# A change to a kernel

A Trainium2 kernel in raw Bass. Each change is traced through the code before it is run; then its result is given, and at the end why.

## The inputs

From the reference program:

~~~python
D_MODEL = 1024
BATCH = 1
SEQ = 256
DEPTH = 2
GRID_W = 64
CTX_LEN = 256
N_MIXERS = 3
HEAD_DIM = 64
ROPE_BASE = 10000.0
ROPE_PAIRS_PER_AXIS = HEAD_DIM // 4
Q_BLOCK = 128
NORM_EPS = 1e-6
NEG_INF = -1e30
DIFF_HEADS = D_MODEL // (2 * HEAD_DIM)
NA_HEADS = D_MODEL // HEAD_DIM
NA_KH_MAX = 8
NA_KW = 16
SWA_HEADS = D_MODEL // HEAD_DIM
SWA_KV_HEADS = SWA_HEADS // 4
SWA_WINDOW = 128
D_FF = 2816
CONV_W = 3
N_LAYERS_A = (DEPTH + N_MIXERS - 1) // N_MIXERS
N_LAYERS_B = (DEPTH + N_MIXERS - 2) // N_MIXERS
N_LAYERS_C = (DEPTH + N_MIXERS - 3) // N_MIXERS
N_BRANCH = 4
BRANCH_WIDTH = D_MODEL // N_BRANCH
NSA_HEADS = BRANCH_WIDTH // HEAD_DIM
NSA_CMP_LEN = 32
NSA_CMP_STRIDE = 16
NSA_CMP_HIDDEN = 2 * HEAD_DIM
NSA_SEL_LEN = 64
NSA_N_SEL = 16
NSA_WINDOW = 512
NSA_FORCE_BONUS = 1.0e4
POOL_WINDOWS = (2, 4, 8, 16)
POOL_GROUP = BRANCH_WIDTH // len(POOL_WINDOWS)
CONV_WIDTH = 3
FOX_HEADS = BRANCH_WIDTH // HEAD_DIM
ROPE_THETA = 500000.0
ROPE_DIM = HEAD_DIM // 4
def setup_inputs(seed=0):
    out = dict(first_inputs(seed))
    for name, value in second_inputs(seed + 1).items():
        if name != "x":
            out[name + "_2"] = value
    return out
def setup_inputs(seed=0):
    import zlib
    import numpy as np
    out = dict(_drawn_inputs(seed))
    spreads = {}
    factors = {'cmp_pos_2': 4.752, 'cmp_b1_2': 23.454, 'cmp_b2_2': 8.0}
    for name, (base, spread) in spreads.items():
        noise = np.random.default_rng([zlib.crc32(name.encode()), seed]).standard_normal(out[name].shape)
        drawn = base * np.exp(spread * noise) if base else spread * noise
        out[name] = __import__('jax').numpy.asarray(drawn.astype(out[name].dtype))
    for name, factor in factors.items():
        out[name] = (out[name] * factor).astype(out[name].dtype)
    return out
~~~

## The kernel

This version passes the check below. Parts that the changes do not touch are left out, as marked.

~~~python
from contextlib import ExitStack
import concourse.bass as bass
import numpy as np
from concourse import mybir
F32 = mybir.dt.float32
F32R = mybir.dt.float32r
U32 = mybir.dt.uint32
ALU = mybir.AluOpType
ACT = mybir.ActivationFunctionType
AX = mybir.AxisListType.X
P = 128
D = 1024
DT = 8
# ... lines 14 to 242 left out
NORM_T = {0: 512, 1: 512, 2: 512, 3: 256, 5: 256, 6: 256, 7: 256}
# ... lines 244 to 263 left out
def bass_two_block_decoder(nc, wstream, first, small, consts, late, rpb, xin, out):
    ctx = ExitStack()
    with ctx:
# ... lines 267 to 500 left out
        def act_square(e, n, m):
            if n == 0:
                e.wait_ge(d_x[m // 4], 16)
            else:
# ... lines 505 to 507 left out
                else:
                    before = [a for a in NORM_T if a < n][-1]
                    wait_sq_taken(e, before, DT - 2 + m)
# ... lines 511 to 600 left out
        def act_norm(e, n, m, free):
            H, base = NORM_T[n] // 256, split_base(n)
            if m == 0 and free:
                e.wait_ge(gemm, free)
            if n == 0:
                e.wait_ge(f_par, m + 1)
            elif m == 0 and n < 4:
                e.wait_ge(ada_par, ada_done(n // 2, 0 if n % 2 == 0 else 3))
            for v, a, z in halves(n):
                e.wait_ge(n_scaled, base + m * H + v + 1)
                if n >= 4:
                    e.activation(NH[:, m, a:z], TMP[:, m % 3, a:z], ACT.Copy).then_inc(n_hi, 1)
                    continue
                e.activation(NH[:, m, a:z], TMP[:, m % 3, a:z], ACT.Identity,
                             bias=norm_shift(n, m, v)).then_inc(n_hi, 1)
                if m % 2:
                    e.wait_ge(n_hi, base + m * H + v + 1)
                    e.activation(TMP[:, m % 3, a:z], TMP[:, m % 3, a:z], ACT.Identity,
                                 bias=norm_shift(n, m, v)).then_inc(n_shift, 1)
        def dve_norm_lo(e, n, m):
            H, base = NORM_T[n] // 256, split_base(n)
            for v, a, z in halves(n):
                e.wait_ge(n_hi, base + m * H + v + 1)
                if n < 4:
                    e.scalar_tensor_tensor(out=NL[:, m, a:z], in0=TMP[:, m % 3, a:z], scalar=norm_shift(n, m, v),
                                           in1=NH[:, m, a:z].bitcast(F32), op0=ALU.add,
                                           op1=ALU.subtract).then_inc(n_lo_v, 1)
                else:
                    e.tensor_tensor(NL[:, m, a:z], TMP[:, m % 3, a:z], NH[:, m, a:z].bitcast(F32),
                                    ALU.subtract).then_inc(n_lo_v, 1)
# ... lines 631 to 638 left out
        def dve_norm(e, n):
            dve_scale(e, n, 0)
            for m in range(DT):
                if m + 1 < DT:
                    dve_scale(e, n, m + 1)
                if m % 2 == 0:
                    dve_norm_lo(e, n, m)
# ... lines 646 to 2063 left out
            act_out(e, l)
        def dve_layer(e, l):
            dve_head(e, l)
            lo_compress_up(e, l, False)
            dve_gates(e, l, 1)
            dve_compress_sum(e, l)
            dve_causal_max(e, l, 0)
            dve_gates(e, l, 2)
            dve_causal_r(e, l, 0)
            dve_compress_down(e, l)
            dve_causal_max(e, l, 1)
            dve_gates(e, l, 0)
            dve_causal_r(e, l, 1)
            dve_causal_max(e, l, 2)
            dve_gates(e, l, 3)
            dve_causal_r(e, l, 2)
            dve_causal_max(e, l, 3)
            lo_prep(e, l, "pool", False)
            dve_causal_r(e, l, 3)
            dve_causal_out(e, l, 0)
            dve_causal_max(e, l, 4)
            lo_prep(e, l, "conv_x", False)
            dve_pool_sums(e, l)
            dve_causal_r(e, l, 4)
            dve_causal_out(e, l, 1)
            dve_causal_max(e, l, 5)
            lo_prep(e, l, "conv_b", False)
            dve_pool_means(e, l)
            dve_causal_r(e, l, 5)
            dve_causal_out(e, l, 2)
            dve_cmp_soft(e, l, 0)
            lo_prep(e, l, "conv_c", False)
            dve_cmp_weigh(e, l, 0)
            dve_conv_u(e, l)
            dve_causal_out(e, l, 3)
            dve_cmp_soft(e, l, 1)
            lo_merge(e, l, 0, 0, False)
            dve_pool_out(e, l)
            dve_cmp_weigh(e, l, 1)
            dve_gated_lo(e, l, 1, POOLED)
            dve_causal_out(e, l, 4)
            lo_merge(e, l, 0, 1, False)
            dve_conv_taps(e, l, 0)
            dve_cmp_out(e, l, 0)
            dve_causal_out(e, l, 5)
            lo_merge(e, l, 0, 2, False)
            dve_conv_taps(e, l, 1)
            dve_conv_gate(e, l)
            dve_cmp_out(e, l, 1)
            lo_merge(e, l, 0, 3, False)
            dve_gated_lo(e, l, 2, CONV_Y)
            for j in range(4):
                lo_merge(e, l, 1, j, False)
            dve_branch(e, l, 0)
            dve_branch(e, l, 1)
            dve_turn_nsa(e, l)
            for j in range(4):
                lo_merge(e, l, 2, j, False)
            dve_turn_fox(e, l)
            dve_branch(e, l, 2)
            for j in range(4):
                lo_merge(e, l, 3, j, False)
            dve_branch(e, l, 3)
            dve_out(e, l)
        def pool_layer(e, l):
            pool_head(e, l)
            lo_compress_up(e, l, True)
            for i in GATE_ORDER:
                lo_prep(e, l, f"g{i}", True)
            pool_pooling(e, l)
            pool_conv_in(e, l)
            for n in range(2):
                for j in range(4):
                    lo_merge(e, l, n, j, True)
            pool_branch(e, l, 0)
            pool_branch(e, l, 1)
            for j in range(4):
                lo_merge(e, l, 2, j, True)
            pool_branch(e, l, 2)
            for j in range(4):
# ... lines 2144 to 2152 stand in the diff
            pe_wait_norm(e, 0, k)
            for j in range(2):
                mm = mm3(e, bank[qk_slot(u) + j][:, :], wh[:, k, P * j:P * j + P], wl[:, k, P * j:P * j + P],
                         NH[:, k, :], NL[:, k, :], k == 0, k == DT - 1)
                if k == DT - 1:
                    mm.then_inc(gemm, 1)
        def pe_start(e):
            e.wait_ge(c_zero, 2)
            for m in range(DT):
# ... lines 2162 to 2177 stand in the diff
            e.wait_ge(d_small, 16)
            e.wait_ge(c_zero, 3)
            e.activation(CB[:, :, 0:2].rearrange("p k v -> p v k"),
                         small_at("c", 0, 16).rearrange("p (v k) -> p v k", v=2), ACT.Silu).then_inc(c_silu, 1)
            e.wait_ge(lam_v, 4)
            e.activation(LAMV[:, 4:6], LAMV[:, 2:4], ACT.Exp).then_inc(lam_exp, 1)
            split_hi(e, 0)
            for j in range(DT):
                act_first_row(e, j)
                if j:
                    act_norm(e, 0, j - 1, 0)
                if j in (1, 3):
                    split_hi(e, (j + 1) // 2)
            act_norm(e, 0, DT - 1, 0)
        def dve_start(e):
            e.memset(ONES[:, 0:1], 1.0).then_inc(c_zero, 1)
            e.memset(ONES[:, 1:2], -0.5).then_inc(c_zero, 1)
            for m in range(1, DT, 2):
                dve_square(e, m)
            e.memset(CB[:, :, :], 0.0).then_inc(c_zero, 1)
            e.wait_ge(d_small, 16)
            lamv = lambda a: SMALL[:, SM["lam"] + a:SM["lam"] + a + 64]
            for j in range(2):
                t = TMP[:, 8, 64 * j:64 * j + 64]
                e.tensor_tensor(t, lamv(128 * j), lamv(128 * j + 64), ALU.mult).then_inc(lam_v, 1)
                e.wait_ge(lam_v, 2 * j + 1)
                e.tensor_reduce(LAMV[:, 2 + j:3 + j], t, AX, ALU.add, negate=False).then_inc(lam_v, 1)
            dve_mean(e, 0)
            split_lo(e, 0, False)
            for j in range(DT):
                dve_first(e, j)
                dve_scale(e, 0, j)
                if j % 2 == 1:
                    dve_norm_lo(e, 0, j - 1)
                if j in (1, 3):
                    split_lo(e, (j + 1) // 2, False)
            e.wait_ge(lam_exp, 1)
            e.tensor_tensor(LAMV[:, 6:7], LAMV[:, 5:6], LAMV[:, 4:5], ALU.subtract).then_inc(lam_v, 1)
            e.wait_ge(lam_v, 5)
            e.tensor_scalar(LAMV[:, 0:1], LAMV[:, 6:7], -LAM_INIT, None, ALU.add).then_inc(lam_v, 1)
            e.tensor_scalar(LAMV[:, 1:2], small_at("subln", 0), 1.0 - LAM_INIT, None, ALU.mult).then_inc(lam_v, 1)
        def pool_start(e):
            pool_rsqrt(e, 0)
            split_lo(e, 0, True)
            pool_norm_lo(e, 0, 1)
            split_lo(e, 1, True)
            pool_norm_lo(e, 0, 3)
            split_lo(e, 2, True)
            pool_norm_lo(e, 0, 5)
            pool_norm_lo(e, 0, 7)
        NORM_FREE = {0: 0, 1: product(("wo", 0, 3), 1), 2: product(("up", 0, 21), 1), 3: product(("wo", 1, 3)),
                     5: product(("up", 1, 21)), 6: product(("out", 0, 3))}
        def pe_finish(e, n):
            pe_rs_rows(e, n)
        def act_finish(e, n):
            act_norm_all(e, n)
        def act_norm_all(e, n):
            for m in range(DT):
                act_norm(e, n, m, NORM_FREE[n])
        def dve_finish(e, n):
            dve_mean(e, n)
            dve_norm(e, n)
        def pool_finish(e, n):
            pool_rsqrt(e, n)
            pool_norm(e, n)
        block = ctx.enter_context(nc.Block())
        @block.sync
        def _(e):
            for a in range(2):
                e.dma_start(X[:, 4 * a:4 * a + 4, :], xin[:, 4 * a:4 * a + 4, :]).then_inc(d_x[a], 16)
            e.dma_start(SMALL[:, :], small).then_inc(d_small, 16)
            e.dma_start(CONST[:, :], consts).then_inc(d_const, 16)
            for v, js in enumerate(((0, 1), (2, 3), (4, 5, 6, 7))):
                load_unit(e, v)
                for j in js:
                    load_first(e, j)
            for v in range(3, NU):
                load_unit(e, v)
            for m in range(DT):
                e.wait_ge(x_res, X_BASE[8] + m + 1)
                e.dma_start(out[:, m, :], X[:, m, 0:256]).then_inc(d_out, 16)
            e.wait_ge(d_out, 16 * DT)
        @block.scalar
        def _(e):
            act_start(e)
            act_qkv(e, 0)
            act_diff(e)
            act_wo(e, 0)
            act_finish(e, 1)
            act_ffn(e, 0)
            act_finish(e, 2)
            e.wait_ge(gemm, product(("down", 0, 1, 7)))
            act_load_bias(e, 0)
            act_qkv(e, 1)
            act_na(e)
            e.wait_ge(att_pv, PV1 + 16)
            e.wait_ge(att_mask, 32)
            e.wait_ge(bias_sb, 8)
            e.dma_start(LATEC[:, :], late).then_inc(d_late, 16)
            act_wo(e, 1)
            act_finish(e, 3)
            act_ffn(e, 1)
            act_norm_all(e, 5)
            e.wait_ge(d_late, 16)
            act_layer(e, 0)
            act_norm_all(e, 6)
            act_layer(e, 1)
        @block.vector
        def _(e):
            dve_start(e)
            e.wait_ge(d_const, 16)
            dve_qkv(e, 0)
            dve_diff(e)
            dve_wo(e, 0)
            dve_gain(e, 0, 1)
            dve_finish(e, 1)
            dve_ffn(e, 0)
# ... lines 2295 to 2453 left out
~~~

## The check

Each version is built for the chip and then run in the instruction-level simulator with its race detector on. The run must end, and the outputs must be finite and agree with the reference within bounds. A version can fail by a data race, a semaphore race, a deadlock, NaN or inf, wrong values, a read of memory that it has not written, or a refusal by the build. The simulator fills memory that was never written with NaN and refuses most reads of bytes that still belong to an earlier tile.

## Change 1, to the kernel above

~~~diff
--- before.py
+++ after.py
@@ -2144,9 +2144,9 @@
                 lo_merge(e, l, 3, j, True)
             pool_branch(e, l, 3)
             pool_out(e, l)
-        FIRST_PIECES = ([], [], [(0, 0)], [(0, 1), (1, 0)], [(1, 1), (0, 2), (1, 2)], [(0, 3), (1, 3), (2, 0)],
-                        [(0, 4), (1, 4), (2, 1), (2, 2)], [(0, 5), (1, 5), (2, 3)],
-                        [(2, 4), (2, 5), (0, 6), (1, 6), (2, 6), (0, 7), (1, 7), (2, 7)])
+        FIRST_PIECES = (([], []), ([], [(0, 0)]), ([(0, 1)], [(1, 0), (1, 1)]), ([(0, 2)], [(1, 2)]),
+                        ([(0, 3)], [(1, 3), (2, 0), (2, 1)]), ([(2, 2)], [(0, 4), (1, 4), (2, 3)]),
+                        ([(2, 4)], [(0, 5), (1, 5), (2, 5)]), ([(0, 6)], [(1, 6), (2, 6), (0, 7), (1, 7), (2, 7)]))
         def pe_piece(e, u, k):
             v, wh, wl = weights(("qkv", 0, u))
             wait_weights(e, v, k)
@@ -2162,16 +2162,14 @@
                 pe_sums(e, 0, m)
             for j in range(DT):
                 pe_first(e, j)
-                pieces = FIRST_PIECES[j]
-                for u, k in pieces[:1]:
+                before, behind = FIRST_PIECES[j]
+                for u, k in before:
                     pe_piece(e, u, k)
                 pe_first_sel(e, j)
                 if j == 0:
                     pe_rs_rows(e, 0)
-                for u, k in pieces[1:]:
+                for u, k in behind:
                     pe_piece(e, u, k)
-            for u, k in FIRST_PIECES[DT]:
-                pe_piece(e, u, k)
         def act_start(e):
             for m in range(0, DT, 2):
                 act_square(e, 0, m)
~~~

### Trace

**Step 1. The hunks.**
- Hunk 1 rewrites `FIRST_PIECES` from nine flat lists into eight pairs `(before, behind)`. It decides when the PE issues `pe_piece(e, u, k)`, which touches banks `bank[qk_slot(u) + j]`, reads `NH[:, k, :]`, `NL[:, k, :]` and the weights, and increments `gemm` at k = 7.
- Hunk 2 rewrites the `pe_start` loop. `before` runs between `pe_first(e, j)` and `pe_first_sel(e, j)`, `behind` runs after the select, and the trailing loop over `FIRST_PIECES[DT]` goes.

**Step 2. Are all pieces still issued once and in order?**
- Unit 0: k = 0 (j=1), 1 (j=2), 2 (j=3), 3 (j=4), 4 (j=5), 5 (j=6), 6 and 7 (j=7).
- Unit 1: 0 and 1 (j=2), 2 (j=3), 3 (j=4), 4 (j=5), 5 (j=6), 6 and 7 (j=7).
- Unit 2: 0 and 1 (j=4), 2 and 3 (j=5), 4 and 5 (j=6), 6 and 7 (j=7).

That makes 24 pieces, k ascending in each unit, so `k == 0` starts and `k == DT - 1` ends each group. The `gemm` increments still come as unit 0, 1, 2. The table has eight entries for j = 0..7, so the index is legal. Accumulation order is intact.

**Step 3. Who produces what a piece waits for?**
`pe_piece` begins with `wait_weights(e, v, k)` and `pe_wait_norm(e, 0, k)`. Its `mm3` reads both `NH[:, k, :]` and `NL[:, k, :]`, so the norm wait must cover the low part too.
- NH[k]: ScalarE, `act_norm(e, 0, k)`, placed after `act_first_row(e, k + 1)` in `act_start` (k = 7 after the loop).
- NL[k], k odd: `pool_norm_lo(e, 0, k)`.
- NL[k], k even: `dve_norm_lo(e, 0, j - 1)` in `dve_start`, guarded by `if j % 2 == 1`. It runs in trip j = k + 1, behind `dve_first(e, j)` and `dve_scale(e, 0, j)`.

Thus NL[0], NL[2], NL[4], NL[6] come in DVE trips 1, 3, 5, 7.

**Step 4. What does `dve_first(e, j)` need?**
Its body is left out. The printed names and order give the chain: `pe_first(j)`, `act_first_row(j)`, `pe_first_sel(j)`, then `dve_first(j)`, after which `dve_scale(e, 0, j)` scales with the parameters. `act_norm` waits `f_par >= m + 1`. The select matmul on the PE can only land in PSUM, and the next printed per-j consumer is `dve_first`. So trip j of DVE is taken to need `pe_first_sel(j)`; the exact wait is not printed.

**Step 5. The old schedule against this chain.**
Old `pieces[:1]` before the select: j=2 (0,0), j=3 (0,1), j=4 (1,1), j=5 (0,3), j=6 (0,4), j=7 (0,5). Every k is at most j - 2, except (1,1) at j - 3. For even k the producing trip k + 1 is at most j - 1, whose select is already issued. The old table respects the chain.

**Step 6. First new trips.**
j=0: nothing. j=1: `before` is empty; (0,0) sits behind `pe_first_sel(1)`. NL[0] comes in DVE trip 1, which needs select 1, already issued. ScalarE needs `pe_first(1)`, also issued. This closes on `behind` coming after the select.

j=2: `before` holds (0,1). NH[1] needs `act_first_row(2)`, fed by `pe_first(2)`, issued. `act_norm` needs `f_par >= 2` and `n_scaled` for m = 1, from DVE trip 1, whose select 1 is issued. NL[1] is the Pool's, after ScalarE's `n_shift` for the odd m. Nothing needs select 2. (1,0) and (1,1) stand behind select 2; unit 1 is loaded before rows 2 and 3, its high split is at ScalarE j = 1 and its DVE low split ends DVE trip 1. This trip can proceed.

**Step 7. Trip j=3: can (0,2) go before select 3?**
The PE has issued `pe_first(3)` and stands in `pe_piece(e, 0, 2)`, with `pe_first_sel(3)` later in its stream.
- ScalarE: `act_first_row(3)` completes, then `act_norm(0, 2)` writes NH[2], since `f_par` = 3 and the scale for m = 2 came from DVE trip 2.
- DVE: trip 2 is finished. At j=2 the guard `j % 2 == 1` is false, so no low part is written. Trip 3 begins with `dve_first(e, 3)`, which needs select 3. `dve_norm_lo(e, 0, 2)` is behind it on the same queue.
- Pool: it writes only NL for 1, 3, 5, 7, so it cannot supply NL[2].

The cycle is: PE at (0,2) waits for NL[2]; NL[2] waits for DVE to pass `dve_first(3)`; that waits for `pe_first_sel(3)`; that stands behind (0,2) on the PE. The Trainium skill's PSUM page says VectorE's queue is strict FIFO and MATMULs start in program order, so neither engine steps around its blocked instruction.

**Step 8. The remaining trips.**
j=4: (0,3) is odd; its NL is the Pool's after `act_norm(0, 3)`, which needs only `pe_first(4)`. It would be fine. (2,0) and (2,1) need the split of unit 2 that the DVE does at the end of trip 3.
j=5: (2,2) was made in trip 3, and (0,4) is behind select 5, the correct side.
j=6: (2,4) was made in trip 5; (0,5) is behind.
j=7: (0,6) stands before select 7, while `dve_norm_lo(e, 0, 6)` is in DVE trip 7. This is the same cycle again.

**Step 9. Banks.**
Units 0 to 2 now start one trip earlier. Whether `qk_slot(u)` shares a bank with the sums, rows or selects is decided in left-out lines, so nothing is claimed there.

**Step 10. Weighing.**
The cycle at j=3 does not depend on timing and is reached before j=7. It rests on the reading that `dve_first(j)` consumes the output of `pe_first_sel(j)`, which the printed order strongly supports. The forecast is a deadlock at piece (0,2), with PE and VectorE waiting on each other.

Verdict before the run: it deadlocks (chance of passing: 6 in 100).

### Result

The version deadlocked.

~~~text
DeadlockException: Deadlock detected!
simulate(): machine quiescent with 19 timeline(s) still parked — deadlock:
  Core 0: PE waits for DVE, DVE waits for PE.
  Core 0: PE is stuck at I-7050 (Matmult, kernel.py:420): n_lo_v (Sem145) is 2 and must be >= 4. DVE I-3433 (TensorScalarPtr, kernel.py:625) would add 1, but comes 5 instructions after I-3425, where DVE is stuck; 33 more instructions would add to it.
  Core 0: DVE is stuck at I-3425 (TensorTensor, kernel.py:487): f_sel (Sem114) is 3 and must be >= 4. PE I-7059 (Matmult, kernel.py:481) would add 1, but comes 8 instructions after I-7050, where PE 
~~~

## Trying a fix

Step 7's cycle: PE at (0, 2) sees `n_lo_v` at 2, needs 4; DVE sees `f_sel` at 3, needs 4. Step 8 names the same slip at (0, 6). Both belong behind their selects; (1, 1) and (2, 5), already producible, can fill `before`. The message is cut.

~~~diff
--- before.py
+++ after.py
@@ -2145,7 +2145,7 @@
             pool_branch(e, l, 3)
             pool_out(e, l)
-        FIRST_PIECES = (([], []), ([], [(0, 0)]), ([(0, 1)], [(1, 0), (1, 1)]), ([(0, 2)], [(1, 2)]),
+        FIRST_PIECES = (([], []), ([], [(0, 0)]), ([(0, 1)], [(1, 0)]), ([(1, 1)], [(0, 2), (1, 2)]),
                         ([(0, 3)], [(1, 3), (2, 0), (2, 1)]), ([(2, 2)], [(0, 4), (1, 4), (2, 3)]),
-                        ([(2, 4)], [(0, 5), (1, 5), (2, 5)]), ([(0, 6)], [(1, 6), (2, 6), (0, 7), (1, 7), (2, 7)]))
+                        ([(2, 4)], [(0, 5), (1, 5)]), ([(2, 5)], [(0, 6), (1, 6), (2, 6), (0, 7), (1, 7), (2, 7)]))
         def pe_piece(e, u, k):
             v, wh, wl = weights(("qkv", 0, u))
~~~

Every even k in `before` now comes from an earlier DVE trip, and odd k comes from the Pool without the current select. All 24 pieces remain, ascending in each unit, with `gemm` still raised as 0, 1, 2. The remaining risk is a left-out bank or buffer wait for unit 2, which starts a trip earlier and was not reached in the failed run. That weighs little against the closed cycle. Chance of passing: 86 in 100.

The patched version passed the check.

The pass confirms that the four edited entries, those for j = 2, 3, 6 and 7, together leave no cycle and that no left-out bank or buffer wait for unit 2 stopped the check; the patched version was not run on a chip. This cures the fault without extra waits. It gives up (0, 2) and (0, 6) ahead of their selects, while (1, 1) moves from behind select 2 to ahead of select 3 and (2, 5) from behind select 6 to ahead of select 7. The two swaps were not tested separately.

## Why change 1 failed

The rule that decides it: on in-order queues, a wait can be met only if neither its producer nor any instruction ahead of that producer on its queue waits, directly or through other queues, for an instruction behind the first wait. Here the producer, `dve_norm_lo(e, 0, 2)`, stands behind `dve_first(e, 3)`, which waits for the select. The Trainium skill's PSUM page gives the order: VectorE is strict FIFO and matmuls start in program order, so a chip would hang too. Before the change, the even pieces ahead of a select, (0, 0) and (0, 4), came after the select that their DVE trip needed.

The trace in hindsight. Step 7 decided it. The result settles the doubt of step 4, which rested on left-out bodies: DVE does wait on `f_sel`, incremented by PE. Steps 3 and 6 inferred the wait on the low part, the Pool's waits and the producer of `f_par` without their bodies; the message shows only the first, as `n_lo_v`. Step 9's bank question was not settled by the deadlock; the patched version, with units 0 to 2 still starting a trip earlier than in the kernel above, passes. Step 8's second cycle was not reached in the failing run, and the patched version removes it along with the first.

To carry over. When work is moved ahead of a producer's instruction on one in-order queue, list for each moved item where every operand is written, and check that neither that write nor anything ahead of it on the writer's queue waits, directly or through other queues, for an instruction now behind the item. Check even and odd indices separately where different engines write them.
